# A change to a kernel

A Trainium2 kernel in Tile for eight cores. Each change is traced through the code before it is run; then its result is given, and at the end why.

## The inputs

From the reference program:

~~~python
D_MODEL = 1024
BATCH = 1
SEQ = 2048
DEPTH = 1
CHUNK = 64
D_MIX = D_MODEL
HEAD_DIM = 64
N_HEADS_A = 8
N_HEADS_B = 8
D_A = N_HEADS_A * HEAD_DIM
D_B = N_HEADS_B * HEAD_DIM
SG_BLOCK = 128
Q_BLOCK = 128
D_FF = 2816
CONV_W = 3
EPS = 1e-6
D_IN = 2 * D_A + 3 * D_B + N_HEADS_B
kernel_name = "hymba_gmlp_fox_convffn"
_drawn_inputs = setup_float32
def setup_float32(seed: int = 0) -> dict:
    key = jax.random.key(0)
    ks = jax.random.split(key, 14)
    L = DEPTH
    nrm = jax.random.normal
    return {
        "x": nrm(ks[0], (BATCH, SEQ, D_MODEL), jnp.float32),
        "norm_mix_g": 1.0 + 0.02 * nrm(ks[1], (L, D_MODEL), jnp.float32),
        "w_in": nrm(ks[2], (L, D_MODEL, D_IN), jnp.float32) * D_MODEL ** -0.5,
        "f_bias": 3.0 + 0.5 * nrm(ks[3], (L, N_HEADS_B), jnp.float32),
        "sg_ln_g": 1.0 + 0.02 * nrm(ks[4], (L, N_HEADS_A, HEAD_DIM), jnp.float32),
        "sg_w": nrm(ks[5], (L, N_HEADS_A, SG_BLOCK, SG_BLOCK), jnp.float32) * SG_BLOCK ** -0.5,
        "sg_b": 1.0 + 0.1 * nrm(ks[6], (L, N_HEADS_A, SG_BLOCK), jnp.float32),
        "w_out": nrm(ks[7], (L, D_MIX, D_MODEL), jnp.float32) * D_MIX ** -0.5,
        "norm_ffn_g": 1.0 + 0.02 * nrm(ks[8], (L, D_MODEL), jnp.float32),
        "w_up": nrm(ks[9], (L, D_MODEL, 2 * D_FF), jnp.float32) * D_MODEL ** -0.5,
        "w_conv": nrm(ks[10], (L, CONV_W, 2 * D_FF), jnp.float32) * CONV_W ** -0.5,
        "b_conv": 0.02 * nrm(ks[11], (L, 2 * D_FF), jnp.float32),
        "w_down": nrm(ks[12], (L, D_FF, D_MODEL), jnp.float32) * D_FF ** -0.5,
        "norm_final_g": 1.0 + 0.02 * nrm(ks[13], (D_MODEL,), jnp.float32),
    }
def setup_float32(seed=0):
    import zlib
    import numpy as np
    out = dict(_drawn_inputs(seed))
    spreads = {}
    factors = {'norm_mix_g': 3.347,
     'sg_ln_g': 7.966,
     'norm_ffn_g': 12.255,
     'b_conv': 24.799,
     'norm_final_g': 20.645,
     'sg_b': 2.865}
    for name, (base, spread) in spreads.items():
        noise = np.random.default_rng([zlib.crc32(name.encode()), seed]).standard_normal(out[name].shape)
        drawn = base * np.exp(spread * noise) if base else spread * noise
        out[name] = __import__('jax').numpy.asarray(drawn.astype(out[name].dtype))
    for name, factor in factors.items():
        out[name] = (out[name] * factor).astype(out[name].dtype)
    return out
def setup_inputs():
    return {k: jnp.asarray(v).astype(jnp.bfloat16) for k, v in setup_float32(0).items()}
~~~

## The kernel

This version passes the check below. Parts that the changes do not touch are left out, as marked.

~~~python
import numpy as np
import concourse.bass as bass
from concourse import mybir
from concourse.kernels.custom_comms.operand import get_peer_info
from concourse.libnrt import PhysicalAddress, logical_to_physical_core_id
BF = mybir.dt.bfloat16
F32 = mybir.dt.float32
AF = mybir.ActivationFunctionType
ALU = mybir.AluOpType
AX = mybir.AxisListType
NEG = -1.0e30
EPS = 1e-6
GROUPS = [list(range(8))]
NJ = 22
def input_shard_spec():
    return {"x": (None, ("core_a", "core_b", "hbm"), None)}
def kernel(tc, ins, outs):
    ET = mybir.EngineType
    with tc.manual_schedule(engines={ET.PE, ET.Activation, ET.DVE, ET.SP}):
        _kernel(tc, ins, outs)
def _kernel(tc, ins, outs):
    nc = tc.nc
    out = outs[0]
    V, S, P, T = nc.vector, nc.scalar, nc.gpsimd, nc.tensor
    SYNC = mybir.DependencyInfo(mybir.DependencyClass.Sync, mybir.DependencyReason.DATA)
    def gate(dma, on):
        tc.add_manual_dep(dma.ins, on.ins.name, SYNC, reason="pace the weight loads")
    cpool_cm = tc.sbuf_pool(name="const", bufs=1)
    cpool = cpool_cm.__enter__()
    big_cm = tc.sbuf_pool(name="big", bufs=1)
    big = big_cm.__enter__()
    WO, LATE, X2 = 45056, 45056 + 16384, 45056 + 16384 + 24576
    xs = cpool.tile([128, 2, 1024], BF, name="xs")
    ident = cpool.tile([128, 128], BF, name="ident")
    mask_ts = cpool.tile([128, 128], BF, name="mask_ts")
    mask_st = cpool.tile([128, 128], BF, name="mask_st")
    w_out = big.tile([128, 8, 1024], BF, name="w_out", offset=WO)
    o_last = big.tile([128, 4, 7, 256], BF, name="o_last", offset=WO)
    w_up = [cpool.tile([128, 8, 2, 256], BF, name=f"w_up{c}") for c in range(8)]
    w_up += [big.tile([128, 8, 2, 256], BF, name=f"w_up{c}", offset=LATE + 8192 * (c - 8)) for c in range(8, 11)]
    x2 = big.tile([128, 2, 1024], F32, name="x2", offset=X2)
    prm_a = cpool.tile([128, 24], F32, name="prm_a")
    prm_b = cpool.tile([128, 88], F32, name="prm_b")
    prm_c = cpool.tile([128, 88], F32, name="prm_c")
    gfin = cpool.tile([128, 1024], BF, name="gfin")
    eps = cpool.tile([128, 1], F32, name="eps")
    mhalf = cpool.tile([128, 1], F32, name="mhalf")
    hm = [[cpool.tile([128, 4, 130], BF, name=f"hm{m}{h}") for h in range(2)] for m in range(2)]
    halo_s = cpool.tile([128, 16], BF, name="halo_s")
    halo_r = cpool.tile([128, 9, 16], BF, name="halo_r")
    w_vf = big.tile([128, 8, 520], BF, name="w_vf", offset=0)
    w_qk = [big.tile([128, 8, 512], BF, name=f"w_qk{w}", offset=8320 + 8192 * w) for w in range(2)]
    w_ua = [big.tile([128, 8, 512], BF, name=f"w_ua{w}", offset=8320 + 16384 + 8192 * w) for w in range(2)]
    PT = [big.tile([128, n * 512], BF, name=f"PT{n}", offset=o)
          for n, o in ((1, 31744), (2, 29696), (3, 26624), (4, 35840), (5, 21504), (6, 15360), (7, 8192), (8, 0))]
    w_dn = [big.tile([128, 2, 1024], BF, name=f"w_dn{c}", offset=4096 * c) for c in range(11)]
    r8 = lambda ap: ap.rearrange("(k p) -> k p", p=128)
    prm_in_a = cpool.tile([24, 128], BF, name="prm_in_a")
    fb = cpool.tile([128, 8], BF, name="fb")
# ... lines 60 to 72 left out
    def bank(b, name, dt=F32, n=1):
        turn["n"] += 1
        return pp.tile([128, (512 if dt == F32 else 1024) * n], dt, name=f"{name}_{turn['n']}", offset=2048 * b)
    with tc.sbuf_pool(name="st1", bufs=1) as sp:
        def ps_1(name, dt=F32):
            turn["A"] += 1
            return bank((turn["A"] - 1) % turn["mod"], name, dt)
        def ps_2(name, dt=F32):
            turn["B"] += 1
            return bank(3 + 2 * ((turn["B"] - 1) % 2), name, dt, 2)
        def ps_t(name, dt=F32):
            return bank(7, name, dt)
        prm_in_b = sp.tile([88, 128], BF, name="prm_in_b")
        prm_in_c = sp.tile([88, 128], BF, name="prm_in_c")
        sel = sp.tile([128, 2], F32, name="sel")
        ones = sp.tile([128, 128], F32, name="ones")
        negtri = sp.tile([128, 128], F32, name="negtri")
        negone = sp.tile([128, 128], F32, name="negone")
        lng = big.tile([128, 512], BF, name="lng", offset=LATE + 20544)
        sgw = big.tile([128, 8, 128], BF, name="sgw", offset=LATE + 21568)
        S.preload_act_table_set("natural_log_exp_and_others")
        warm = sp.tile([128, 512], BF, name="warm")
# ... lines 95 to 102 left out
        P.dma_start(out=sel[:], in_=nc.inline_tensor(sel_np, name="sel_tab")[:, :])
        P.affine_select(out=ident[:], in_=ones[:], pattern=[[-1, 128]], compare_op=ALU.is_equal, fill=0.0, base=0,
                        channel_multiplier=1)
        P.affine_select(out=negtri[:], in_=negone[:], pattern=[[1, 128]], compare_op=ALU.is_ge, fill=0.0, base=0,
                        channel_multiplier=-1)
        wps0 = ps_t("warm_ps")
        def warm_up(n):
            for _ in range(n):
                T.matmul(wps0[:, 0:512], lhsT=warm[:, 0:128], rhs=warm[:], start=True, stop=True)
# ... lines 112 to 117 left out
        qT = big.tile([128, 2048], BF, name="qT", offset=LATE)
        kT = big.tile([128, 2048], BF, name="kT", offset=LATE + 4096)
        vr = big.tile([128, 16, 65], BF, name="vr", offset=LATE + 8192)
        q_snd = big.tile([64, 8, 256], BF, name="q_snd", offset=LATE + 10272)
        k_snd = big.tile([64, 8, 256], BF, name="k_snd", offset=LATE + 14368)
        c_snd = sp.tile([24, 256], BF, name="c_snd")
        v_snd = big.tile([128, 8, 2, 65], BF, name="v_snd", offset=LATE + 18464)
# ... lines 125 to 131 left out
        zeros = sp.tile([128, 128], BF, name="zeros")
# ... lines 133 to 135 left out
        P.affine_select(out=mask_ts[:], in_=zeros[:], pattern=[[-1, 128]], compare_op=ALU.is_ge, fill=NEG, base=0,
                        channel_multiplier=1)
        P.affine_select(out=mask_st[:], in_=zeros[:], pattern=[[1, 128]], compare_op=ALU.is_ge, fill=NEG, base=0,
                        channel_multiplier=-1)
        P.dma_start(out=sgw[:], in_=ins["sg_w"][0].rearrange("h t s -> t h s"))
        P.dma_start(out=prm_in_a[8:16, :], in_=r8(ins["norm_ffn_g"][0]))
        P.dma_start(out=prm_in_a[16:24, :], in_=ins["sg_b"][0])
        junk = sp.tile([128, 1024], BF, name="junk")
        ss = sp.tile([128, 2], F32, name="ss")
        rs = sp.tile([128, 2], F32, name="rs")
        xn = sp.tile([128, 2, 1024], BF, name="xn")
        hT = sp.tile([128, 8, 256], BF, name="hT")
        tpa = ps_1("tpa", BF)
        T.transpose(tpa[:, 0:8], prm_in_a[0:8, :], ident[0:8, 0:8])
        S.activation(out=junk[:], in_=xs[:, 0, :], func=AF.Square, accum_out=ss[:, 0:1])
        V.tensor_tensor_reduce(out=xn[:, 1, :], in0=xs[:, 1, :], in1=xs[:, 1, :], scale=1.0, scalar=0.0, op0=ALU.mult,
                               op1=ALU.add, accum_out=ss[:, 1:2])
        S.activation(out=rs[:], in_=ss[:], func=AF.Ln, bias=eps[:], scale=1.0 / 1024)
        S.activation(out=rs[:], in_=rs[:], func=AF.Exp, scale=-0.5)
# ... lines 155 to 163 left out
        V.tensor_copy(out=prm_a[:, 0:8], in_=tpa[:, 0:8])
# ... lines 165 to 173 left out
        ls = sp.tile([128, 2, 8], F32, name="ls")
        fa = sp.tile([128, 2, 8], F32, name="fa")
        fe = sp.tile([128, 2, 8], F32, name="fe")
# ... lines 177 to 185 left out
        V.tensor_tensor(out=fa[:], in0=fps[:, 0:16].rearrange("p (m h) -> p m h", m=2),
                        in1=fb[:].unsqueeze(1).to_broadcast([128, 2, 8]), op=ALU.add)
        S.activation(out=fe[:], in_=fa[:], func=AF.Abs)
        S.activation(out=fe[:], in_=fe[:], func=AF.Exp, scale=-1.0)
        S.activation(out=fe[:], in_=fe[:], func=AF.Ln, bias=1.0)
        V.scalar_tensor_tensor(out=ls[:], in0=fa[:], scalar=0.0, in1=fe[:], op0=ALU.min, op1=ALU.subtract)
        ls3 = sp.tile([128, 2, 8, 3], F32, name="ls3")
# ... lines 193 to 200 left out
        ch = sp.tile([24, 256], BF, name="ch")
        cm = sp.tile([24, 256], BF, name="cm")
        r1 = sp.tile([24, 256], F32, name="r1")
        def decay():
            cps = ps_1("cps")
            l0 = ls3[:, 0].rearrange("p h a -> p (h a)")
            l1 = ls3[:, 1].rearrange("p h a -> p (h a)")
            T.matmul(cps[0:24, 0:128], lhsT=l0, rhs=negtri[:], start=True, stop=True)
            T.matmul(cps[0:24, 128:256], lhsT=l0, rhs=negone[:], start=True, stop=False)
            T.matmul(cps[0:24, 128:256], lhsT=l1, rhs=negtri[:], start=False, stop=True)
            V.tensor_copy(out=ch[:], in_=cps[0:24, 0:256])
            V.scalar_tensor_tensor(out=r1[:], in0=ch[:], scalar=sel[0:24, 0:1], in1=cps[0:24, 0:256], op0=ALU.mult, op1=ALU.add)
            V.tensor_copy(out=cm[:], in_=r1[:])
            V.scalar_tensor_tensor(out=c_snd[:], in0=cm[:], scalar=sel[0:24, 1:2], in1=r1[:], op0=ALU.mult, op1=ALU.add)
        for w, snd in ((0, q_snd), (1, k_snd)):
            scl = 0.125 if w == 0 else 1.0
            for cp in range(2):
# ... lines 218 to 223 left out
                for e in range(2):
# ... lines 225 to 228 left out
                    else:
                        V.tensor_scalar(out=dst, in0=src, scalar1=scl, scalar2=None, op0=ALU.mult)
                if w == 0 and cp == 0:
                    decay()
# ... lines 233 to 246 left out
        nmz = sp.tile([128, 16, 98], BF, name="nmz")
        P.memset(nmz[:].rearrange("p i c -> p (i c)").bitcast(F32), 0.0)
        u = sp.tile([128, 2, 512], BF, name="u")
        va = big.tile([128, 2, 512], F32, name="va", offset=X2)
        cen = big.tile([128, 2, 512], F32, name="cen", offset=X2 + 4096)
        vn = sp.tile([128, 2, 512], BF, name="vn")
        ua_ps = {}
        def ua(half, dst, m, k0=0, k1=8):
            if k0 == 0:
                ua_ps[half, m] = ps_2("uaps")
            ps = ua_ps[half, m]
            for k in range(k0, k1):
                T.matmul(ps[:, 0:512], lhsT=hT[:, k, m * 128:(m + 1) * 128], rhs=w_ua[half][:, k, :],
                         start=(k == 0), stop=(k == 7))
            if k1 == 8:
                S.activation(out=dst[:, m, :], in_=ps[:, 0:512], func=AF.Gelu)
        hv = lambda t: t[:].rearrange("p m (h d) -> p (m h) d", d=64)
        mu = sp.tile([128, 16], F32, name="mu")
        var = sp.tile([128, 16], F32, name="var")
        wT = sp.tile([128, 8, 128], BF, name="wT")
        pre = sp.tile([128, 8], F32, name="pre")
        tot = sp.tile([128, 8], F32, name="tot")
        selr = sp.tile([128, 128], F32, name="selr")
        oh = sp.tile([128, 8], BF, name="oh")
        om = sp.tile([128, 8], BF, name="om")
        o1 = sp.tile([128, 8], F32, name="o1")
        ol2 = sp.tile([128, 8, 2], BF, name="ol2")
# ... lines 274 to 276 left out
        def offsets():
            V.tensor_copy(out=tot[64:70, :], in_=kT[64:70, :].rearrange("p (r t) -> p r t", r=8)[:, :, 255])
            V.tensor_tensor_scan(out=pre[64:70, 1:8], data0=ones[64:70, 0:7], data1=tot[64:70, 0:7], initial=0.0,
                                 op0=ALU.mult, op1=ALU.add)
            ops = ps_1("ops")
            T.matmul(ops[:, 0:8], lhsT=selr[64:70, :], rhs=pre[64:70, :], start=True, stop=True)
            r3 = slice(64, 67)
            V.tensor_copy(out=oh[r3, :], in_=ops[r3, 0:8])
            V.scalar_tensor_tensor(out=o1[r3, :], in0=oh[r3, :], scalar=sel[r3, 0:1], in1=ops[r3, 0:8], op0=ALU.mult, op1=ALU.add)
            V.tensor_copy(out=om[r3, :], in_=o1[r3, :])
            for e in range(2):
                V.scalar_tensor_tensor(out=ol2[r3, :, e], in0=om[r3, :], scalar=sel[r3, 1:2], in1=o1[r3, :],
                                       op0=ALU.mult, op1=ALU.add)
            V.tensor_copy(out=kT[r3, :].bitcast(F32).rearrange("p (r t) -> p r t", r=8),
                          in_=ol2[r3].rearrange("p r e -> p (r e)").bitcast(F32).unsqueeze(2).to_broadcast([3, 8, 128]))
        part = big.tile([128, 16, 32], F32, name="part", offset=33792)
        def head_sums(dst):
            src, w = hv(va), 32
            while w > 1:
                P.tensor_tensor(out=part[:, :, 0:w], in0=src[:, :, 0:w], in1=src[:, :, w:2 * w], op=ALU.add)
                src, w = part, w // 2
            P.tensor_tensor(out=dst[:], in0=part[:, :, 0], in1=part[:, :, 1], op=ALU.add)
        ua(1, va, 0)
        offsets()
        ua(1, va, 1)
        def sg_cen():
            head_sums(mu)
            P.tensor_scalar(out=mu[:], in0=mu[:], scalar1=1.0 / 64, scalar2=None, op0=ALU.mult)
            P.tensor_tensor(out=hv(cen), in0=hv(va), in1=mu[:].unsqueeze(2).to_broadcast([128, 16, 64]), op=ALU.subtract)
        def sg_sq():
            P.tensor_tensor(out=va[:], in0=cen[:], in1=cen[:], op=ALU.mult)
        def sg_gain(x):
            m, c = x // 2, slice(256 * (x % 2), 256 * (x % 2) + 256)
            P.tensor_tensor(out=cen[:, m, c], in0=cen[:, m, c], in1=lng[:, c], op=ALU.mult)
        def sg_var():
            head_sums(var)
        def sg_vn():
            S.activation(out=var[:], in_=var[:], func=AF.Ln, bias=eps[:], scale=1.0 / 64)
            S.activation(out=var[:], in_=var[:], func=AF.Exp, scale=-0.5)
            P.tensor_tensor(out=hv(vn), in0=hv(cen), in1=var[:].unsqueeze(2).to_broadcast([128, 16, 64]), op=ALU.mult)
        def sg_wT():
            tpw = ps_1("tpw", BF)
            for h in range(8):
                T.transpose(tpw[:, h * 128:(h + 1) * 128], sgw[:, h, :], ident[:])
            V.tensor_copy(out=wT[:].rearrange("p h t -> p (h t)"), in_=tpw[:])
            P.memset(wT[64:128, :, 0:64], 0.0)
        def conv_prm():
            tpb = ps_1("tpb", BF)
            T.transpose(tpb[:, 0:88], prm_in_b[:], ident[0:88, 0:88])
            T.transpose(tpb[:, 128:216], prm_in_c[:], ident[0:88, 0:88])
            T.transpose(tpb[:, 256:280], prm_in_a[:], ident[0:24, 0:24])
            V.tensor_copy(out=prm_a[:, 8:24], in_=tpb[:, 264:280])
            V.tensor_copy(out=prm_b[:], in_=tpb[:, 0:88])
            V.tensor_copy(out=prm_c[:], in_=tpb[:, 128:216])
        o_snd = sp.tile([128, 16, 64], BF, name="o_snd")
        reduces = []
        pm_of, ov_of, rec_of, p2_of = {}, {}, {}, {}
        def p1_chunk(g, i, b0, b1):
            if g not in pm_of:
                pm_of[g] = sp.tile([128, 2, 4], F32, name="pm", tag="pm", bufs=3)
            ps = ps_1("p1")
            n = (b1 - b0) * 128
            diag = b1 == i + 1
            T.matmul(ps[:, 0:n], lhsT=qT[:, i * 128:(i + 1) * 128], rhs=kT[:, b0 * 128:b1 * 128], start=True, stop=not diag)
            if diag:
                T.matmul(ps[:, n - 128:n], lhsT=ident[:], rhs=mask_ts[:], start=False, stop=True)
            r = V.tensor_reduce(out=pm_of[g][:, i % 2, b0 // 4:b0 // 4 + 1], in_=ps[:, 0:n], axis=AX.X, op=ALU.max)
            reduces.append((n, r))
        def p1_max(g):
            V.tensor_reduce(out=nmz[:, 2 * g:2 * g + 2, 96], in_=pm_of[g][:, :, 0:g // 2 + 1], axis=AX.X, op=ALU.max)
        def rowmax(g):
            tr = ps_1("tr")
            for il in range(2):
                T.matmul(tr[0:97, il * 128:il * 128 + 128], lhsT=nmz[:, 2 * g + il, 0:97], rhs=ident[:], start=True, stop=True)
            V.tensor_copy(out=qT[96:97, g * 256:(g + 1) * 256], in_=tr[96:97, 0:256])
        def p2_half(g, c, h, x):
            if h == 0:
                p2_of[g, c] = bank(3 + 2 * x, "p2", n=2)
            ps = p2_of[g, c]
            pt = PT[g]
            q0 = g * 256
            n = 512 * h
            for b in range(4 * c + 2 * h, 4 * c + 2 * h + 2):
                diag = b >= 2 * g
                w = 128 if b == 2 * g + 1 else 256
                T.matmul(ps[:, n:n + w], lhsT=kT[:, b * 128:(b + 1) * 128], rhs=qT[:, q0 + 256 - w:q0 + 256],
                         start=True, stop=not diag)
                if diag:
                    T.matmul(ps[:, n:n + 128], lhsT=ident[:], rhs=mask_st[:], start=False, stop=True)
                n += w
            if h == 1 or 4 * c + 2 == 2 * g + 2:
                S.activation(out=pt[:, c * 1024:c * 1024 + n], in_=ps[:, 0:n], func=AF.Exp)
                return n
            return 0
        in_t = lambda g: g > 3 or g in (0, 2)
        def pv_part(g, il, b0, b1):
            pt = PT[g]
            if g not in ov_of:
                ov_of[g] = bank(7 if in_t(g) else 2, "ov")
                if g == 3:
                    turn["mod"] = 2
            ov = ov_of[g]
            i = 2 * g + il
            for b in range(b0, b1):
                o0 = b * 256 + (il * 128 if b < 2 * g + 1 else 0)
                T.matmul(ov[:, il * 65:il * 65 + 65], lhsT=pt[:, o0:o0 + 128], rhs=vr[:, b, :], start=(b == 0), stop=(b == i))
        def pv_rec(g):
            rec_of[g] = sp.tile([128, 2], F32, name="rec", tag="rec", bufs=2)
            V.reciprocal(out=rec_of[g][:], in_=ov_of[g][:, 0:130].rearrange("p (i d) -> p i d", i=2)[:, :, 64])
        def pv_norm(g):
            V.tensor_tensor(out=o_snd[:, 2 * g:2 * g + 2, :],
                            in0=ov_of[g][:, 0:130].rearrange("p (i d) -> p i d", i=2)[:, :, 0:64],
                            in1=rec_of[g][:].unsqueeze(2).to_broadcast([128, 2, 64]), op=ALU.mult)
        def attention(extra):
            p1 = [(g, i, b0, min(b0 + 4, i + 1)) for g in range(7, -1, -1) for i in (2 * g, 2 * g + 1) for b0 in range(0, i + 1, 4)]
# ... lines 392 to 395 left out
            a_free, b_free = [0.0, 0.0, 0.0], [0.0, 0.0]
            ready_q, ready_p, normed, ov_at, later = {}, {}, {8: 0.0}, {}, []
            left = lambda lst, g: sum(1 for x in lst if x[0] == g)
            hop = 110
            INF = 1e12
# ... lines 401 to 403 left out
            while p1 or p2 or pv:
                cand = []
                if p1:
                    cand.append((min(a_free) + hop, 1))
                if trq:
                    cand.append((max(trq[0][1], min(a_free) + hop), 0))
                if p2:
                    g, c, h = p2[0]
                    if h:
                        t = 0.0
                    elif g in ready_q:
                        t = max(ready_q[g], min(b_free) + hop)
                    else:
                        t = INF
                    cand.append((t, 3))
                if pv:
                    g = pv[0][0]
                    if g not in ready_p or (g <= 3 and p1):
                        t = INF
                    elif g > 3:
                        t = max(ready_p[g], normed[g + 1]) if g + 1 in normed else INF
                    else:
                        t = max([ready_p[g]] + [normed[x] for x in (g + 2,) if x in normed and x < 8]) if g == 3 or g + 2 in normed else INF
                        if g == 3 and g not in ov_at:
                            t = max(t, a_free[2] + hop)
                    cand.append((t, 2))
                now = [k for t, k in cand if t <= pe]
                if now:
                    k = min(now, key=lambda k: {0: 0, 1: 1, 2: 3, 3: 2 if act < pe + 250 else 4}[k])
                else:
                    t, k = min(cand + [(x[0], 9) for x in later])
                    assert t < INF
                    pe0, pe = pe, max(pe, t)
                for it in sorted([x for x in later if x[0] <= pe], key=lambda x: x[0]):
                    later.remove(it)
                    it[1](it[0])
                if not now and len(mixed) == 3 and fill and turn["mod"] == 2:
                    while fill and pe0 + 263 <= t + 100:
                        fill.pop(0)()
                        pe0 += 263
                    pe = max(pe, pe0)
                if k == 9:
                    continue
                if k == 0:
                    g, _ = trq.pop(0)
                    rowmax(g)
                    pe += 132
# ... lines 451 to 453 left out
                elif k == 1:
                    g, i, b0, b1 = p1.pop(0)
                    n = (b1 - b0) * 128
                    pe += n * 0.52 + (66 if b1 == i + 1 else 0)
                    x = a_free.index(min(a_free))
                    dve = max(dve, pe + hop) + 67 + 1.042 * n
                    a_free[x] = dve
                    p1_chunk(g, i, b0, b1)
                    lf = left(p1, g)
                    if not lf:
                        p1_max(g)
                        dve += 80
                        def mix(t, x):
                            nonlocal pe, dve
                            extra["mix", x]()
                            mixed.append(x)
                            pe = max(pe, t) + (270 if x < 2 else 540)
                            dve = max(dve, pe + hop) + (1100 if x < 2 else 700)
                            if x < 2:
                                later.append((dve + (hop if x else -500), lambda t: mix(t, x + 1)))
                        trq.append((g, dve + hop))
                        if g == 0:
                            later.append((dve + hop, lambda t: mix(t, 0)))
                    if (g, lf) in extra:
                        tp, ta, td = extra[g, lf]()
# ... lines 479 to 483 left out
                elif k == 3:
                    g, c, h = p2.pop(0)
                    if h == 0:
                        bx = b_free.index(min(b_free))
                        b_free[bx] = INF
                    n = p2_half(g, c, h, bx)
                    pe += (2 * 133) if 4 * c + 2 * h < 2 * g else 4 * 66 + 66
                    if n:
                        act = max(act, pe + hop) + 52 + n / 1.2
                        b_free[bx] = act
                    if not left(p2, g):
                        ready_p[g] = act + hop
                else:
                    g, il, b0, b1 = pv.pop(0)
                    if g == 3:
                        ov_at[g] = 2
                        a_free[2] = INF
                    pv_part(g, il, b0, b1)
                    pe += (b1 - b0) * 34
                    if not left(pv, g):
                        def rec(t, g=g):
                            nonlocal dve
                            pv_rec(g)
                            dve = max(dve, t) + 77
                            later.append((dve + hop, lambda t, g=g: norm(t, g)))
                        def norm(t, g):
                            nonlocal dve
                            pv_norm(g)
                            dve = max(dve, t) + 205
                            normed[g] = dve + hop
                        later.append((pe + hop, rec))
            while later:
                it = min(later, key=lambda x: x[0])
# ... lines 517 to 520 left out
        outa = sp.tile([128, 2, 512], BF, name="outa")
        mix_s = sp.tile([128, 2, 4, 128], BF, name="mix_s")
        mix_o = [sp.tile([128, 4, 128], BF, name=f"mix_o{m}") for m in range(2)]
        wps = {}
        def proj(m, nn, k0, k1):
            c = slice(nn * 512, nn * 512 + 512)
            for k in range(k0, k1):
                T.matmul(wps[m, nn][:], lhsT=mix_s[:, m, k, :] if k < 4 else mix_o[m][:, k - 4, :], rhs=w_out[:, k, c],
                         start=False, stop=(k == 7))
        def pre(m, nn, k):
            if k < 0:
                if (m, nn) == (1, 0):
                    load_early()
                wps[m, nn] = bank((3, 0)[m] + nn, "wps")
                T.matmul(wps[m, nn][:], lhsT=ident[:], rhs=xs[:, m, nn * 512:nn * 512 + 512], start=True, stop=False)
            else:
                proj(m, nn, k, k + 1)
        def sg_mix(hh):
            mx = ps_1("mx")
            for h in range(4):
                T.matmul(mx[:, h * 128:(h + 1) * 128], lhsT=wT[:, 4 * hh + h, :],
                         rhs=vn[:, :, 64 * (4 * hh + h):64 * (4 * hh + h) + 64], start=True, stop=True)
            for h4 in range(4):
                h = 4 * hh + h4
                V.scalar_tensor_tensor(
                    out=outa[:, :, 64 * h:64 * h + 64], in0=mx[:, h4 * 128:(h4 + 1) * 128].rearrange("p (m d) -> p m d", m=2),
                    scalar=prm_a[:, 16 + h:17 + h], in1=u[:, :, 64 * h:64 * h + 64], op0=ALU.add, op1=ALU.mult)
        def sg_out():
            tp = ps_1("tpo", BF)
            for m in range(2):
                for k in range(4):
                    T.transpose(tp[:, m * 512 + k * 128:m * 512 + (k + 1) * 128], outa[:, m, k * 128:(k + 1) * 128], ident[:])
            for m in range(2):
                V.tensor_copy(out=mix_s[:, m].rearrange("p k t -> p (k t)"), in_=tp[:, m * 512:m * 512 + 512])
        def ex(f, pe_cost, act_cost, dve_cost=0):
            f()
            return pe_cost, act_cost, dve_cost
        def u_part(x):
            ua(0, u, x // 4, 2 * (x % 4), 2 * (x % 4) + 2)
            if x == 7:
                S.preload_act_table_set("natural_log_exp_and_others")
        extra = {(7, 7 - x): lambda x=x: ex(lambda: u_part(x), 530, (0, 0, 0, 478, 0, 0, 0, 478 + 1283)[x]) for x in range(8)}
        sg_cen()
        extra[6, 4] = lambda: ex(sg_sq, 0, 0)
        for x, at in enumerate(((6, 3), (6, 2), (6, 1), (6, 0))):
            extra[at] = lambda x=x: ex(lambda: sg_gain(x), 0, 0)
        extra[5, 4] = lambda: ex(sg_wT, 530, 0, 1130)
        extra[4, 2] = lambda: ex(conv_prm, 270, 0, 360)
# ... lines 569 to 575 left out
        wo = ins["w_out"][0].rearrange("(k p) c -> p k c", p=128)
        early = [(w_out[:, 2 * h:2 * h + 2, :], wo[:, 2 * h:2 * h + 2, :]) for h in range(2)]
        wb = ins["w_out"][0, 512:1024, :].rearrange("(j s e d) c -> e s d j c", s=2, e=2, d=64)
        early += [(w_out[64 * s2:64 * s2 + 64, 4 + 2 * e:6 + 2 * e, :], wb[e, s2]) for e in range(2) for s2 in range(2)]
        ups = [[(w_up[c][:, :, a, :], up_g[:, :, a, 256 * c:256 * c + 256]) for a in range(2)] for c in range(11)]
        n_early = 5
        for c in range(n_early):
            early += ups[c]
        def load_early():
            total = sum(cst for cst, _ in reduces)
            acc, marks = 0, []
            for cst, r in reduces:
                marks.append((acc / total, r))
                acc += cst
            for li, (dst, src) in enumerate(early):
                d = nc.sync.dma_start(out=dst, in_=src)
                gate(d, [r for f, r in marks if f <= 0.85 * li / len(early)][-1])
        extra["fill"] = [lambda nn=nn, k=k: pre(1, nn, k) for nn in range(2) for k in range(-1, 4)]
        attention(extra)
        S.preload_act_table_set("silu_and_others")
        o_rcv = sp.tile([128, 2, 8, 64], BF, name="o_rcv")
        with tc.collective(replica_groups=GROUPS, shared_outs=[o_rcv[:]], sems=1) as cc:
            (s_o,) = cc.sems
            n = cc.remote_dma_broadcast_einops(
                o_rcv[:], o_snd[:].rearrange("p (s m) d -> p s m d", s=8), remote_sem=s_o, rearrange="R p S m d -> S p m R d")
            cc.wait_inc(s_o, n, acquire=[o_rcv[:]])
        ss2 = [[sp.tile([128, 1], F32, name=f"ss2{m}{h}") for h in range(2)] for m in range(2)]
        rs2 = [sp.tile([128, 1], F32, name=f"rs2{m}") for m in range(2)]
        gffn = sp.tile([128, 512], BF, name="gffn")
        P.dma_start(out=gffn[:], in_=ins["norm_ffn_g"][0, 0:512].partition_broadcast(128))
        xm = [[big.tile([128, 512], BF, name=f"xm{m}{h}", offset=40960 + 1024 * (2 * m + h)) for h in range(2)] for m in range(2)]
        tph = {}
        def square(m, nn):
            S.activation(out=junk[:, 0:512], in_=wps[m, nn][:], func=AF.Square, scale=1.0 / 32, accum_out=ss2[m][nn][:])
            if nn == 0:
                P.tensor_scalar(out=ss2[m][0][:], in0=ss2[m][0][:], scalar1=EPS, scalar2=None, op0=ALU.add)
            else:
                P.tensor_tensor(out=ss2[m][0][:], in0=ss2[m][0][:], in1=ss2[m][1][:], op=ALU.add)
                P.tensor_tensor(out=rs2[m][:], in0=ss2[m][0][:], in1=mhalf[:, 0:1], op=ALU.pow)
        def normed(m):
            V.scalar_tensor_tensor(out=xm[m][0][:], in0=wps[m, 0][:], scalar=rs2[m][:, 0:1], in1=gffn[:], op0=ALU.mult, op1=ALU.mult)
            S.activation(out=xm[m][1][:], in_=wps[m, 1][:], func=AF.Copy, scale=rs2[m][:, 0:1])
        def flip(m):
            for h in range(2):
                tph[m, h] = bank(((5, 6), (2, 7))[m][h], "tph", BF)
                for k in range(4):
                    T.transpose(tph[m, h][:, k * 128:(k + 1) * 128], xm[m][h][:, k * 128:(k + 1) * 128], ident[:])
        def gained(m):
            S.copy(out=hm[m][0][:, :, 2:130], in_=tph[m, 0][:, 0:512].rearrange("p (k t) -> p k t", k=4))
            V.tensor_tensor(out=hm[m][1][:, :, 2:130], in0=tph[m, 1][:, 0:512].rearrange("p (k t) -> p k t", k=4),
                            in1=prm_a[:, 12:16].unsqueeze(2).to_broadcast([128, 4, 128]), op=ALU.mult)
        rest = [lambda nn=nn, k=k: pre(0, nn, k) for nn in range(2) for k in range(-1, 4)]
        rest.pop(0)()
        tpo = [bank((6, 5)[m], "tpo2", BF) for m in range(2)]
        for m in (1, 0):
            for k in range(4):
                T.transpose(tpo[m][:, k * 128:(k + 1) * 128], o_rcv[:, m, 2 * k:2 * k + 2, :].rearrange("p r d -> p (r d)"), ident[:])
        arrive = V.tensor_copy(out=mix_o[1][:].rearrange("p k t -> p (k t)"), in_=tpo[1][:, 0:512])
        S.copy(out=mix_o[0][:].rearrange("p k t -> p (k t)"), in_=tpo[0][:, 0:512])
        rest.pop(0)()
        rest.pop(0)()
        for nn in range(2):
            proj(1, nn, 4, 8)
        square(1, 0)
        square(1, 1)
        for f in rest[0:2]:
            f()
        proj(0, 0, 4, 8)
        square(0, 0)
        normed(1)
        for f in rest[2:]:
            f()
        flip(1)
        proj(0, 1, 4, 8)
        gained(1)
        square(0, 1)
        for nn in range(2):
            V.tensor_copy(out=x2[:, 1, nn * 512:nn * 512 + 512], in_=wps[1, nn][:])
        normed(0)
        for h in range(2):
            P.tensor_copy(out=halo_s[:, 8 * h:8 * h + 8].rearrange("p (k t) -> p k t", k=4), in_=hm[1][h][:, :, 128:130])
        with tc.collective(replica_groups=GROUPS, shared_outs=[halo_r[:]], sems=1) as cc:
            (s_h,) = cc.sems
            n = cc.remote_dma_broadcast_einops(halo_r[:, 1:9, :], halo_s[:], remote_sem=s_h, repeat="R p f -> S p R f")
            cc.wait_inc(s_h, n, acquire=[halo_r[:]])
        dns = [(w_dn[c][:], dn[:, 2 * c:2 * c + 2, :]) for c in range(11)]
        nc.sync.dma_start(out=gfin[:], in_=ins["norm_final_g"][:].partition_broadcast(128))
        late = dns[0:4]
        for c in range(n_early, 11):
            late += ups[c] + ([dns[c - 1]] if c - 1 >= 4 else [])
        late.append(dns[10])
        for li, (dst, src) in enumerate(late):
            d = nc.sync.dma_start(out=dst, in_=src)
            if li == 0:
                gate(d, arrive)
    pid = nc.vector.partition_id()
    pid_sp = nc.sync.partition_id()
    def to_first(cc, pieces):
        for arm in tc.SwitchCoreId([mybir.EngineType.Pool]):
            rank = arm.logical % 8
            core = lambda r: PhysicalAddress.from_phys(
                logical_to_physical_core_id(arm.logical - rank + r, arm.node_id_4), node_id=arm.node_id_4)
            if rank:
                info = get_peer_info(arm.pa, core(0))
                for sem, dst, src in pieces:
                    cc.remote_dma(dst[:, rank - 1, :], src, remote_sem=sem, pid=info.peer_pid,
                                  routing_id=info.peer_routing_id, dma_engine_mask=info.peer_dma_mask)
            else:
                total = sum(bin(get_peer_info(core(r), core(0)).peer_dma_mask).count("1") for r in range(1, 8))
                cc.wait_entry_barrier(synchronizes=[dst for _, dst, _ in pieces])
                for sem, dst, _ in pieces:
                    cc.wait_inc(sem, total, acquire=[dst])
    with tc.sbuf_pool(name="ffn", bufs=1, reuse_waits="tile") as fp:
        accs = {}
        ups_n = [0]
        acts = {}
        def up_mm(ps, m, j, a, c0, c1):
            for k in range(8):
                T.matmul(ps[:, c0:c1], lhsT=w_up[j // 2][:, k, a, (j % 2) * 128:(j % 2) * 128 + 128],
                         rhs=hm[m][k // 4][:, k % 4, c0:c1], start=(k == 0), stop=(k == 7))
        def up_all(m, j, c0):
            pss = []
            for a in range(2):
                ps = bank((2, 7, 0, 1)[ups_n[0] % 4], "up")
                ups_n[0] += 1
                pss.append(ps)
                up_mm(ps, m, j, a, c0, 130)
            return pss
        def up(m, j, pss, prev):
            zs = []
            if prev is not None:
                gate_up(*prev)
            for a in range(2):
                ps = pss[a]
                c = a * NJ + j
                y = fp.tile([128, 128], F32, name=f"y{a}", tag=f"y{a}", bufs=3)
                S.activation(out=y[:], in_=ps[:, 2:130], func=AF.Identity, bias=prm_c[:, 44 + c:45 + c], scale=prm_c[:, c:c + 1])
                V.scalar_tensor_tensor(out=y[:], in0=ps[:, 1:129], scalar=prm_b[:, 44 + c:45 + c], in1=y[:],
                                       op0=ALU.mult, op1=ALU.add)
                z = fp.tile([128, 128], BF if a else F32, name=f"z{a}", tag=f"z{a}", bufs=3)
                V.scalar_tensor_tensor(out=z[:], in0=ps[:, 0:128], scalar=prm_b[:, c:c + 1], in1=y[:], op0=ALU.mult, op1=ALU.add)
                zs.append(z)
            return zs
        def gate_up(m, j, zs):
            sg = fp.tile([128, 128], BF, name="sg", tag="sg", bufs=3)
            S.activation(out=sg[:], in_=zs[0][:], func=AF.Silu)
            at = fp.tile([128, 128], BF, name="at", tag="at", bufs=9)
            P.tensor_tensor(out=at[:], in0=sg[:], in1=zs[1][:], op=ALU.mult)
            acts[m, j] = at
        def down(m, j):
            for nn in range(2):
                if j == 0:
                    accs[m, nn] = bank((3, 5)[m] + nn, "acc")
                T.matmul(accs[m, nn][:], lhsT=acts[m, j][:], rhs=w_dn[j // 2][:, j % 2, nn * 512:(nn + 1) * 512],
                         start=(j == 0), stop=(j == NJ - 1))
        def finish(m):
            x3 = fp.tile([128, 1024], F32, name="x3", tag="x3", bufs=1)
            xg = fp.tile([128, 1024], F32, name="xg", tag="xg", bufs=1)
            jk = fp.tile([128, 1024], BF, name="jk", tag="jk", bufs=1)
            sf = fp.tile([128, 4], F32, name="sf", tag="sf", bufs=2)
            sm = fp.tile([128, 1], F32, name="sm", tag="sm", bufs=2)
            y = fp.tile([128, 1024], BF, name="yo", tag="yo", bufs=2)
            last = m == 0
            n = 2 if last else 4
            w = 1024 // n
            q = lambda i, w=256: slice(i * w, i * w + w)
            def add(i):
                V.tensor_tensor(out=x3[:, q(i, w)], in0=accs[m, i * w // 512][:, i * w % 512:i * w % 512 + w], in1=x2[:, m, q(i, w)], op=ALU.add)
            def square(i):
                S.activation(out=jk[:, q(i, w)], in_=x3[:, q(i, w)], func=AF.Square, scale=1.0 / 32, accum_out=sf[:, i:i + 1])
            def gain(i):
                P.tensor_tensor(out=xg[:, q(i)], in0=x3[:, q(i)], in1=gfin[:, q(i)], op=ALU.mult)
            def bias(i):
                P.tensor_scalar(out=sf[:, i:i + 1], in0=sf[:, i:i + 1], scalar1=EPS, scalar2=None, op0=ALU.add)
            def scale():
                for i in range(1, n):
                    P.tensor_tensor(out=sf[:, 0:1], in0=sf[:, 0:1], in1=sf[:, i:i + 1], op=ALU.add)
                P.tensor_tensor(out=sm[:], in0=sf[:, 0:1], in1=mhalf[:, 0:1], op=ALU.pow)
            def mul(i):
                if not last:
                    P.tensor_scalar(out=y[:, q(i)], in0=xg[:, q(i)], scalar1=sm[:, 0:1], scalar2=None, op0=ALU.mult)
                elif i < 2:
                    S.activation(out=y[:, q(i)], in_=xg[:, q(i)], func=AF.Copy, scale=sm[:, 0:1])
                else:
                    V.scalar_tensor_tensor(out=y[:, q(i)], in0=x3[:, q(i)], scalar=sm[:, 0:1], in1=gfin[:, q(i)],
                                           op0=ALU.mult, op1=ALU.mult)
            def send():
                o3 = out[0].rearrange("(r m p) c -> m p r c", m=2, p=128)[m]
                if last:
                    order = (0, 2, 1, 3)
                    to_first(fcc, [(fcc.sems[i], o_last[:, i], y[:, q(i)]) for i in order])
                    with tc.If(pid_sp == 0):
                        nc.sync.dma_start(out=o3[:, 0, :], in_=y[:])
                        for i in order:
                            nc.sync.dma_start(out=o3[:, 1:8, q(i)], in_=o_last[:, i])
                else:
                    to_first(fcc, [(fcc.sems[4], o_first[:], y[:])])
                    with tc.If(pid_sp == 0):
                        nc.sync.dma_start(out=o3[:, 0, :], in_=y[:])
                        nc.sync.dma_start(out=o3[:, 1:8, :], in_=o_first[:])
            f = lambda g, *i: lambda: [g(x) for x in i]
            if last:
                return [f(add, 0), f(square, 0), f(gain, 0, 1), f(bias, 0), f(add, 1), f(square, 1), scale, f(mul, 0, 2, 1, 3), send]
            pcs = [f(add, 0)] + [lambda i=i: (add(i), square(i - 1), gain(i - 1)) for i in range(1, 4)]
            return pcs + [lambda: (square(3), gain(3), bias(0)), scale] + [f(mul, i) for i in range(4)] + [send]
        def halo():
            for h in range(2):
                V.tensor_copy(out=hm[0][h][:, :, 0:2],
                              in_=halo_r[:, :, 8 * h:8 * h + 8].rearrange("p r f -> p r f")[:, bass.ds(pid, 1), :].rearrange("p r (k t) -> p (r k) t", k=4))
        def first_half():
            flip(0)
            gained(0)
            S.copy(out=hm[1][0][:, :, 0:2], in_=hm[0][0][:, :, 128:130])
            V.tensor_copy(out=hm[1][1][:, :, 0:2], in_=hm[0][1][:, :, 128:130])
        def keep(m, nn):
            S.copy(out=x2[:, m, nn * 512:nn * 512 + 512], in_=wps[m, nn][:])
        o_first = fp.tile([128, 7, 1024], BF, name="o_first")
        fcc_cm = tc.collective(replica_groups=GROUPS, shared_outs=[o_last[:], o_first[:]], sems=5)
        fcc = fcc_cm.__enter__()
        steps = [(m, j) for m in (1, 0) for j in range(NJ)]
        pend, done = [], False
        nd, prev = 0, None
        for x, (m, j) in enumerate(steps):
            if x == NJ - 6:
                halo()
            if x == 0:
                pss = [up_all(1, 0, 2), up_all(1, 1, 2)]
                first_half()
                for jj in range(2):
                    for a in range(2):
                        up_mm(pss[jj][a], 1, jj, a, 0, 2)
            zs = up(m, j, pss[x] if x < 2 else up_all(m, j, 0), prev)
            while nd <= x - 3 - x // 11:
                down(*steps[nd])
                nd += 1
            prev = (m, j, zs)
            if x < 2:
                keep(0, x)
            if nd >= NJ and not done:
                done = True
                pend = finish(1)
            if pend:
                pend.pop(0)()
        gate_up(*prev)
        while nd < len(steps):
            down(*steps[nd])
            nd += 1
        for f in finish(0):
            f()
        fcc_cm.__exit__(None, None, None)
    pp_cm.__exit__(None, None, None)
    big_cm.__exit__(None, None, None)
    cpool_cm.__exit__(None, None, None)
~~~

## The check

Each version is built for the chip and then run in the instruction-level simulator with its race detector on. The run must end, and the outputs must be finite and agree with the reference within bounds. A version can fail by a data race, a semaphore race, a deadlock, NaN or inf, wrong values, a read of memory that it has not written, or a refusal by the build. The simulator fills memory that was never written with NaN and refuses most reads of bytes that still belong to an earlier tile. Tile gives a tile its slot at its first write; tiles of one tag take their slots in the order in which the code first writes them, while other ready work may be reordered; a deadlock over slots is found when the kernel is built.

## Change 1, to the kernel above

~~~diff
--- before.py
+++ after.py
@@ -599,9 +599,9 @@
             n = cc.remote_dma_broadcast_einops(
                 o_rcv[:], o_snd[:].rearrange("p (s m) d -> p s m d", s=8), remote_sem=s_o, rearrange="R p S m d -> S p m R d")
             cc.wait_inc(s_o, n, acquire=[o_rcv[:]])
-        ss2 = [[sp.tile([128, 1], F32, name=f"ss2{m}{h}") for h in range(2)] for m in range(2)]
-        rs2 = [sp.tile([128, 1], F32, name=f"rs2{m}") for m in range(2)]
-        gffn = sp.tile([128, 512], BF, name="gffn")
+        ss2 = [[cpool.tile([128, 1], F32, name=f"ss2{m}{h}") for h in range(2)] for m in range(2)]
+        rs2 = [cpool.tile([128, 1], F32, name=f"rs2{m}") for m in range(2)]
+        gffn = cpool.tile([128, 512], BF, name="gffn")
         P.dma_start(out=gffn[:], in_=ins["norm_ffn_g"][0, 0:512].partition_broadcast(128))
         xm = [[big.tile([128, 512], BF, name=f"xm{m}{h}", offset=40960 + 1024 * (2 * m + h)) for h in range(2)] for m in range(2)]
         tph = {}
@@ -648,16 +648,16 @@
         flip(1)
         proj(0, 1, 4, 8)
         gained(1)
+        for nn in range(2):
+            S.copy(out=x2[:, 1, nn * 512:nn * 512 + 512], in_=wps[1, nn][:])
         square(0, 1)
-        for nn in range(2):
-            V.tensor_copy(out=x2[:, 1, nn * 512:nn * 512 + 512], in_=wps[1, nn][:])
-        normed(0)
         for h in range(2):
             P.tensor_copy(out=halo_s[:, 8 * h:8 * h + 8].rearrange("p (k t) -> p k t", k=4), in_=hm[1][h][:, :, 128:130])
         with tc.collective(replica_groups=GROUPS, shared_outs=[halo_r[:]], sems=1) as cc:
             (s_h,) = cc.sems
             n = cc.remote_dma_broadcast_einops(halo_r[:, 1:9, :], halo_s[:], remote_sem=s_h, repeat="R p f -> S p R f")
             cc.wait_inc(s_h, n, acquire=[halo_r[:]])
+    def load_late():
         dns = [(w_dn[c][:], dn[:, 2 * c:2 * c + 2, :]) for c in range(11)]
         nc.sync.dma_start(out=gfin[:], in_=ins["norm_final_g"][:].partition_broadcast(128))
         late = dns[0:4]
@@ -701,27 +701,41 @@
                 pss.append(ps)
                 up_mm(ps, m, j, a, c0, 130)
             return pss
-        def up(m, j, pss, prev):
-            zs = []
+        def last_tap(m, j, pss):
+            ys = []
+            for a in range(2):
+                c = a * NJ + j
+                y = fp.tile([128, 128], F32, name=f"y{a}", tag=f"y{a}", bufs=3)
+                S.activation(out=y[:], in_=pss[a][:, 2:130], func=AF.Identity, bias=prm_c[:, 44 + c:45 + c], scale=prm_c[:, c:c + 1])
+                ys.append(y)
+            return ys
+        def tap(a, j, ps, lo, y, z):
+            w = prm_b[:, 44 * lo + a * NJ + j:44 * lo + a * NJ + j + 1]
+            V.scalar_tensor_tensor(out=z[:], in0=ps[:, lo:lo + 128], scalar=w, in1=y[:], op0=ALU.mult, op1=ALU.add)
+        def linear_half(m, j, pss, ys, z0):
+            z = fp.tile([128, 128], BF, name="z1", tag="z1", bufs=3)
+            tap(1, j, pss[1], 0, ys[1], z)
+            return z
+        def conv(m, j, pss, ys, prev):
+            w1 = prm_b[:, 44 + NJ + j:45 + NJ + j]
+            t1 = fp.tile([128, 128], F32, name="t1", tag="t1", bufs=2)
+            S.activation(out=t1[:], in_=pss[1][:, 1:129], func=AF.Copy, scale=w1)
+            P.tensor_tensor(out=ys[1][:], in0=ys[1][:], in1=t1[:], op=ALU.add)
+            tap(0, j, pss[0], 1, ys[0], ys[0])
             if prev is not None:
                 gate_up(*prev)
-            for a in range(2):
-                ps = pss[a]
-                c = a * NJ + j
-                y = fp.tile([128, 128], F32, name=f"y{a}", tag=f"y{a}", bufs=3)
-                S.activation(out=y[:], in_=ps[:, 2:130], func=AF.Identity, bias=prm_c[:, 44 + c:45 + c], scale=prm_c[:, c:c + 1])
-                V.scalar_tensor_tensor(out=y[:], in0=ps[:, 1:129], scalar=prm_b[:, 44 + c:45 + c], in1=y[:],
-                                       op0=ALU.mult, op1=ALU.add)
-                z = fp.tile([128, 128], BF if a else F32, name=f"z{a}", tag=f"z{a}", bufs=3)
-                V.scalar_tensor_tensor(out=z[:], in0=ps[:, 0:128], scalar=prm_b[:, c:c + 1], in1=y[:], op0=ALU.mult, op1=ALU.add)
-                zs.append(z)
-            return zs
-        def gate_up(m, j, zs):
-            sg = fp.tile([128, 128], BF, name="sg", tag="sg", bufs=3)
-            S.activation(out=sg[:], in_=zs[0][:], func=AF.Silu)
+            z0 = fp.tile([128, 128], F32, name="z0", tag="z0", bufs=3)
+            tap(0, j, pss[0], 0, ys[0], z0)
+            return m, j, pss, ys, z0
+        def gate_up(m, j, pss, ys, z0):
+            z1 = linear_half(m, j, pss, ys, z0)
             at = fp.tile([128, 128], BF, name="at", tag="at", bufs=9)
-            P.tensor_tensor(out=at[:], in0=sg[:], in1=zs[1][:], op=ALU.mult)
+            P.tensor_tensor(out=at[:], in0=sgs.pop((m, j))[:], in1=z1[:], op=ALU.mult)
             acts[m, j] = at
+        sgs = {}
+        def silu(m, j, pss, ys, z0):
+            sgs[m, j] = fp.tile([128, 128], BF, name="sg", tag="sg", bufs=3)
+            S.activation(out=sgs[m, j][:], in_=z0[:], func=AF.Silu)
         def down(m, j):
             for nn in range(2):
                 if j == 0:
@@ -799,16 +813,24 @@
             if x == NJ - 6:
                 halo()
             if x == 0:
-                pss = [up_all(1, 0, 2), up_all(1, 1, 2)]
+                pss = [up_all(1, 0, 2)]
+                early = [last_tap(1, 0, pss[0])]
+                normed(0)
+                pss.append(up_all(1, 1, 2))
+                early.append(last_tap(1, 1, pss[1]))
                 first_half()
+                load_late()
                 for jj in range(2):
                     for a in range(2):
                         up_mm(pss[jj][a], 1, jj, a, 0, 2)
-            zs = up(m, j, pss[x] if x < 2 else up_all(m, j, 0), prev)
+            ps2 = pss[x] if x < 2 else up_all(m, j, 0)
+            if prev is not None:
+                silu(*prev)
+            ys = early[x] if x < 2 else last_tap(m, j, ps2)
+            prev = conv(m, j, ps2, ys, prev)
             while nd <= x - 3 - x // 11:
                 down(*steps[nd])
                 nd += 1
-            prev = (m, j, zs)
             if x < 2:
                 keep(0, x)
             if nd >= NJ and not done:
@@ -816,6 +838,7 @@
                 pend = finish(1)
             if pend:
                 pend.pop(0)()
+        silu(*prev)
         gate_up(*prev)
         while nd < len(steps):
             down(*steps[nd])
~~~

### Trace

1. Hunks in order.
 - `ss2`, `rs2`, `gffn` move from `sp` to `cpool`.
 - The `x2[:, 1]` copies move from DVE to ACT, ahead of `square(0, 1)`. `normed(0)` leaves the `st1` block.
 - The `gfin`/`w_dn`/`w_up` loads become `load_late()`.
 - `up` splits into `last_tap`, `tap`, `linear_half`, `conv`; `gate_up` loses its Silu to `silu`. New tag `t1` (bufs 2); tags y0, y1, z0, z1, sg, at keep their counts.
 - At x == 0 the order becomes `up_all(1,0,2)`, tap, `normed(0)`, `up_all(1,1,2)`, tap, `first_half`, `load_late`, then columns 0:2. The loop calls `silu(*prev)`, `last_tap`, `conv`, and one `silu` after the loop.

2. Who writes the moved names? `square` writes `ss2`, and the Pool `pow` writes `rs2`, before `normed` reads it; `P.dma_start(out=gffn[:]...` fills `gffn`. All three are now read after `st1` closes, and they live in `cpool`, which stays open. The other operands of `normed(0)` are `wps[0, nn]` (PSUM pool) and `xm` (big). `junk` in `sp` is last used by `square(0, 1)`, still inside the block. No `sp` tile is read after the block.

3. Space, in bytes per partition.
 - `cpool`: xs 4096, ident and masks 768, w_up 65536, prm 800, gfin 2048, eps and mhalf 64, hm 4 x 1056, halos 320, prm_in_a 256, fb 32: 78144. The new tiles add 1024 + 6 x 32 = 1216, giving 79360.
 - `big` ends at X2 + 8192 = 94208.
 - `ffn`: o_first 14336, y 3072, z0 1536, z1 768, sg 768, at 2304, x3 and xg 8192, jk 2048, sf and sm 128, yo 4096: 37248; with t1 2 x 512 it is 38272.
 - Sum 211840, against about 208 KiB (about 212,800): about 1,000 to spare.
 - The printed `sp` tiles had about 38336 with the moved ones, so the old peak was at least 210688; `sp` loses what `cpool` gains. Lines 60 to 72 could hold another `cpool` tile, which the print cannot settle. On the printed tiles it fits.

4. Does ACT copying `x2` break anything? `S.copy(out=x2[:, 1, ...], in_=wps[1, nn][:])` reads banks 0 and 1, F32 to F32. Its PSUM read and SBUF write are legal for ScalarE. `up_all(1,1,2)` writes banks 0 and 1 (`(2, 7, 0, 1)[ups_n[0] % 4]` with ups_n 2, 3) as new tiles, which wait for the old tile's readers: DVE `normed(1)`, ACT `normed(1)`, and these copies. All precede it in the code.

5. Can the fixed queues form a cycle at x = 0?
 - PE: `up_all(1,0)`, `up_all(1,1)`, `flip(0)`, columns 0:2.
 - ACT: x2 copies, `square(0,1)`, tap 0, half of `normed(0)`, tap 1, `gained(0)`, `hm[1]` halo copy.
 - DVE: half of `normed(0)`, its `gained(0)`, its halo copy.
 - Tap 0 needs only the first `up_all`, which needs `gained(1)`, already queued, and banks 2 and 7 released by it. `normed(0)` needs `rs2[0]`, from Pool after `square(0,1)`. `flip(0)` needs both halves of `normed(0)`, and banks 5 and 6 freed by the `tpo` copies. Columns 0:2 need both halo copies, after `flip(0)`. Every arrow points to an earlier item, so the graph is acyclic.

6. Is the early tap reading complete data? `last_tap` reads `pss[a][:, 2:130]`, exactly the columns written with c0 = 2. The later matmul on columns 0:2 with start at k = 0 clears the bank's written bits, not its data, according to the Trainium skill's PSUM page; columns 2:130 accumulate nothing more. That PE write also comes after ACT's read of the same tile, a tracked same-bank pair. `t1` reads 1:129 and `tap(..., 0, ...)` reads 0:128 only in `conv`, after columns 0:2 are traced.

7. PSUM lifetime: `linear_half` for step x now runs in step x+1's `conv`. Step 0 has banks 2/7, step 1 has 0/1, step 2 takes 2/7 again. The last read of step 0's `pss[1]` is in `conv` at x = 1, before `up_all` at x = 2. At x = 23, the pair of step 22 is read in the `conv` of 23, and step 24 reuses it. Step 43 is read by the final `gate_up`.

8. Slots. y0/y1: at step x the live `y1` tiles are x-1 (until `gate_up`) and x, or 0 and 1 at the start, within 3. `z0` dies in `silu` one step later. `sg` is written and consumed within one step. `t1` for x needs Pool's addition for x-2. `at`: at x = 43 tile 42 is written while downs through 36 are queued by step 42 (42-3-3 = 36), and slot reuse needs 33; at x = 22, tile 21 needs 12 and downs through 17 are queued. No slot waits on later code.

9. Values. The original sum was bias + w2·ps[2:130] + w1·ps[1:129] + w0·ps[0:128]. `tap` indexes `44 * lo + a * NJ + j`: lo = 1 gives the old 44 + c, lo = 0 the old c. For a = 1, `w1` is column 44 + 22 + j, the same c, then Pool adds t1. `scale=w1` is a per-partition F32 scale with Copy, a form ACTIVATE takes. Pool's operands are ys[1] and t1, both SBUF F32, so no PSUM is touched. `linear_half` reads ys[1] after that add, a tracked dependency. The product uses `sgs.pop((m, j))`: step 0's silu runs at x = 1 before its `gate_up`, and the last runs after the loop. The key always exists.

10. `load_late` timing. `w_dn[10]` at 40960..45056 overlaps `xm` (40960 + 1024·(2m+h)). `flip(0)`, the last reader, is now traced before the load, so the load waits for the release. Steps 0 and 1 use `w_up[0]`, loaded in `load_early` (c 0 to 4). `w_up[5]` is first needed at step 10 and `w_dn[0]` at step 3, both after the load. `gfin` is read from `finish(1)` onward. Rebinding `early` at x == 0 harms `load_early` only if that is called afterwards; its call sits in `pre(1, 0, -1)` from `extra["fill"]`, consumed in attention (partly left out), which precedes.

11. Collectives: `fcc` is entered before `normed(0)`. `o_last` overlaps `w_out`, whose last read `proj(0, 1, 4, 8)` precedes. Of the kernel's data the halo sends need only `hm[1]` columns 128:130, which depend on no halo arrival, so no core waits for its peers in a ring.

12. Nothing fails on the printed lines. The riskiest new access is the delayed read of `pss[1]` in `linear_half`, closed by `gate_up(*prev)` inside `conv`, ahead of the `up_all` that retakes the bank. The thin space margin in step 3 is the remaining doubt. The forecast is a pass.

Verdict before the run: it passes the check (chance of passing: 83 in 100).

### Result

The version passed the check.

## Why change 1 passed

A near version deadlocked:

~~~text
concourse.bass_interp.DeadlockException: Deadlock detected!
Tile xm01_1094 (needed by I-1227, InstActivation from kernel.py::617) is waiting for a slot of tag 'offset=41984 bytes=1024 bufs=1 align_bytes=32' of pool 'big' (bufs=1); live tiles on the bytes of that tag's free slots: w_dn10_155.
Tile xm00_1093 (needed by I-1226, InstTensorScalarPtr from kernel.py::616) is waiting for a slot of tag 'offset=40960 bytes=1024 bufs=1 align_bytes=32' of pool 'big' (bufs=1); live tiles on the bytes of that tag's free slots: w_dn10_155.
If tiles on the same bytes must be live at the same time, give one of them other bytes, for example with offset= or a larger ring window.
[cut]
~~~

From that version to this one:

~~~diff
--- before.py
+++ after.py
@@ -658,4 +658,5 @@
             n = cc.remote_dma_broadcast_einops(halo_r[:, 1:9, :], halo_s[:], remote_sem=s_h, repeat="R p f -> S p R f")
             cc.wait_inc(s_h, n, acquire=[halo_r[:]])
+    def load_late():
         dns = [(w_dn[c][:], dn[:, 2 * c:2 * c + 2, :]) for c in range(11)]
         nc.sync.dma_start(out=gfin[:], in_=ins["norm_final_g"][:].partition_broadcast(128))
@@ -819,4 +820,5 @@
                 early.append(last_tap(1, 1, pss[1]))
                 first_half()
+                load_late()
                 for jj in range(2):
                     for a in range(2):
~~~

The place most easily broken is the shared range of `xm` and `w_dn[10]`. By the printed offsets `w_dn[10]` takes 4096·10 = 40960 up to 45056, and the four `xm` tiles take 40960 + 1024·(2m+h), the same bytes.

Change 1 moves `normed(0)`, the first write of `xm[0][0]` and `xm[0][1]`, to the x == 0 step. Here `load_late()` is called after `first_half()`, so both tiles are written, and read by `flip(0)`, before the load of `w_dn[10]` is traced. That load can then wait for a release which does not depend on it.

The near version lacks `def load_late():` and its call, so the same loads stand in the `st1` block, ahead of `normed(0)`. Its message names `xm01_1094` and `xm00_1093` waiting for slots held by `w_dn10_155`. By the code, `w_dn[10]` is released only after `down` at j = 20 and 21. Those need `hm`, whose missing columns come through `flip(0)` from `xm`, so the wait is a cycle. The message prints the two waits and the holder; the rest of the cycle follows from the code.

In the original kernel `normed(0)` stood before the loads and protected the range.

The deciding rule, stated in the check: a tile gets its slot at its first write.

The trace in hindsight. The forecast was right. Step 10 decided it: it names the 40960..45056 overlap and puts `flip(0)` before the load. It treats the order as a wait for release and does not spell out the reverse order, which the near version shows to deadlock. Step 12 ranks another access as riskiest.

Step 2 is false on one point: it says that all three moved names are read after `st1` closes. `normed(0)` reads only `rs2` and `gffn`; `ss2` is read only inside `square`, whose last call `square(0, 1)` stays in the block, so moving it was not needed and does no harm. Step 4's list of readers leaves out `square(1, 0)` and `square(1, 1)`, which also come earlier. The space sum (211840, with about 1,000 left), the `at` counts and the bank numbers recount correctly.

The result settles two doubts: step 3's unprinted `cpool` tiles did not overflow, and step 10's use of the partly left-out attention code for the `early` rebinding did no harm. It says nothing about the chip.

To carry over. When a change delays the first write of a tile placed by `offset=`, check that no later-lived tile on the same bytes, such as a preloaded weight, is now written first in code order.
